# A change to a kernel

A Trainium2 kernel in Tile. Each change is traced through the code before it is run; then its result is given, and at the end why.

## The inputs

From the reference program:

~~~python
D_MODEL = 1024
BATCH = 1
SEQ = 256
DEPTH = 1
HEAD_DIM = 64
BRANCH_W = D_MODEL // 4
N_BRANCH = 4
N_HEADS = BRANCH_W // HEAD_DIM
SC_K = 3
SB_BLOCK = 128
SSM_GROUPS = 2
SSM_STATE = 64
SSM_CONV_K = 4
SSM_CHUNK = 256
SSM_CONV_DIM = BRANCH_W + 2 * SSM_GROUPS * SSM_STATE
MOBA_BLOCK = 256
MOBA_TOPK = 3
MOBA_QCHUNK = 128
SEQ_MULTIPLE = 256
FFN_HIDDEN = ((8 * D_MODEL + 3 * 256 - 1) // (3 * 256)) * 256
RMS_EPS = 1e-6
W_A_IN = 3 * BRANCH_W
W_B_IN = 3 * BRANCH_W
W_C_IN = BRANCH_W + SSM_CONV_DIM + N_HEADS
W_D_IN = 3 * BRANCH_W
W_G_IN = N_BRANCH * D_MODEL
IN_SPLITS = [W_A_IN, W_A_IN + W_B_IN, W_A_IN + W_B_IN + W_C_IN,
             W_A_IN + W_B_IN + W_C_IN + W_D_IN]
N_IN = W_A_IN + W_B_IN + W_C_IN + W_D_IN + W_G_IN
DEPTH_2 = 2
N_MIXERS = 2
RET_HEADS = 4
RET_QK_DIM = D_MODEL // RET_HEADS
RET_V_DIM = 2 * RET_QK_DIM
RET_QK_WIDTH = RET_HEADS * RET_QK_DIM
RET_V_WIDTH = RET_HEADS * RET_V_DIM
RET_IN_WIDTH = 2 * RET_QK_WIDTH + 2 * RET_V_WIDTH
def setup_inputs(seed=0):
    out = dict(first_inputs(seed))
    for name, value in second_inputs(seed + 1).items():
        if name != "x":
            out[name + "_2"] = value
    return out
def setup_inputs(seed=0):
    import zlib
    import numpy as np
    out = dict(_drawn_inputs(seed))
    spreads = {}
    factors = {}
    for name, (base, spread) in spreads.items():
        noise = np.random.default_rng([zlib.crc32(name.encode()), seed]).standard_normal(out[name].shape)
        drawn = base * np.exp(spread * noise) if base else spread * noise
        out[name] = __import__('jax').numpy.asarray(drawn.astype(out[name].dtype))
    for name, factor in factors.items():
        out[name] = (out[name] * factor).astype(out[name].dtype)
    return out
~~~

## The kernel

This version passes the check below. Parts that the changes do not touch are left out, as marked.

~~~python
from contextlib import ExitStack
import numpy as np
import concourse.bass as bass
import concourse.tile as tile
from concourse import mybir
from concourse._compat import with_exitstack
F32 = mybir.dt.float32
F32R = mybir.dt.float32r
I32 = mybir.dt.int32
AF = mybir.ActivationFunctionType
ALU = mybir.AluOpType
AX = mybir.AxisListType
P = 128
D = 1024
S = 256
KD = 8
FF = 2816
NFF = FF // P
E = 8
FE = 3584
NFE = FE // P
UN = 2048
UE = 42
EPS = 1e-6
NEG = -1.0e30
C_N1, C_N2, C_FG, C_MIX0, C_MIX1, C_FFN0, C_FFN1 = (8 * i for i in range(7))
C_SNG = 56
C_CA = 58
C_SCW = 64
C_SCB = 80
C_SD = 84
C_GN = 86
C_DTB = 102
C_ALOG = 106
C_RDL = 110
C_SMALL = 118
NCOL = 118 + 8 * 4 + 8 * 8
O_ID = 0
O_TLT = 128
O_IOTA = 256
O_BEF = 384
O_IO8 = 512
O_MD = 520
O_MS = 904
O_TLE = 1288
O_TGE = 1544
NCST = 1672
H_F2 = 2 * 134 + 1
@with_exitstack
def kernel_body(
    ctx: ExitStack,
    tc: tile.TileContext,
    xT_d: bass.AP,
    ws_d: bass.AP,
    cols_d: bass.AP,
    cst_d: bass.AP,
    rot_d: bass.AP,
    fnorm_d: bass.AP,
    out: bass.AP,
    stop: str = "",
    dbg: dict | None = None,
):
    nc = tc.nc
    NU = ws_d.shape[0]
    WB = 4
    HP = 300
    ZB = 1
    HU = UN // 2
    NRAW, R2N, R3N, R4N = 6, 4, 2, 1
    const = ctx.enter_context(tc.tile_pool(name="const", bufs=1))
    rawp = ctx.enter_context(tc.tile_pool(name="rawp", bufs=NRAW))
    wp = ctx.enter_context(tc.tile_pool(name="wp", bufs=WB))
    psp = ctx.enter_context(tc.tile_pool(name="psp", bufs=2, space=bass.MemoryType.PSUM))
    ctx.enter_context(tc.manual_schedule(engines={mybir.EngineType.PE, mybir.EngineType.SP}))
    def dump(name, ap):
        if dbg and name in dbg:
            nc.gpsimd.dma_start(dbg[name], ap.bitcast(F32) if ap.dtype != F32 else ap)
    raw = []
    wq = []
    nf = [0]
    def fetch(pool):
        if nf[0] < NU:
            t = pool.tile([P, UN], F32, tag="raw", name="raw")
            for h in range(2 if nf[0] == 0 else 1):
                n = HU if nf[0] == 0 else UN
                nc.sync.dma_start(t[:, h * n:(h + 1) * n], ws_d[nf[0]][:, h * n:(h + 1) * n])
                if nf[0] == 0 and h == 0:
                    for k in range(2, KD, 2):
                        nc.sync.dma_start(xT[:, k:k + 2], xT_d[:, k:k + 2])
            raw.append((t, pool))
            nf[0] += 1
    def more_room(name, n):
        pool = ctx.enter_context(tc.tile_pool(name=name, bufs=n))
        for _ in range(n):
            fetch(pool)
    half_ = [0, 0]
    def split(scales=None):
        if not raw or (half_[1] == H_F2 and scales is None):
            return
        half_[1] += 1
        r = raw[0][0][:, half_[0] * HU:(half_[0] + 1) * HU]
        wh = wp.tile([P, HU], F32R, tag="wh", name="wh")
        wl = wp.tile([P, HU], F32R, tag="wl", name="wl")
        if scales is None:
            nc.scalar.activation(out=wh, in_=r, func=AF.Copy)
            nc.vector.tensor_tensor(out=wl, in0=r, in1=wh.bitcast(F32), op=ALU.subtract)
        else:
            for t in range(2):
                o = slice(t * 512, t * 512 + 512)
                nc.scalar.activation(out=wh[:, o], in_=r[:, o], func=AF.Copy, scale=scales[:, t:t + 1])
                nc.vector.scalar_tensor_tensor(out=wl[:, o], in0=r[:, o], scalar=scales[:, t:t + 1],
                                               in1=wh[:, o].bitcast(F32), op0=ALU.mult, op1=ALU.subtract)
        wq.append((wh, wl))
        if half_[0]:
            fetch(raw.pop(0)[1])
        half_[0] ^= 1
    side = []
    def beside(gen, wait=1):
        side.append([wait, gen])
    def advance(item):
        try:
            item[0] = next(item[1]) or 1
        except StopIteration:
            side.remove(item)
    def finish_side():
        while side:
            for item in list(side):
                advance(item)
    def chain(*gens):
        for g in gens:
            yield from g()
    def half(ahead=True):
        for item in list(side):
            item[0] -= 1
            if item[0] <= 0:
                advance(item)
        if ahead:
            split()
        return wq.pop(0)
    def bank(tag="mm", shape=(P, 2, S)):
        return psp.tile(list(shape), F32, tag=tag, name=tag, bufs={"mm": 4, "sd": 2, "dn": 2}[tag])
    mm = nc.tensor.matmul
    def mm3T(ps, u, b, xh, xl, start, stop):
        wh, wl = u
        c = slice(b * P, (b + 1) * P)
        mm(ps, wh[:, c], xh, start=start, stop=False)
        mm(ps, wh[:, c], xl, start=False, stop=False)
        mm(ps, wl[:, c], xh, start=False, stop=stop)
    def unitT(xh, xl):
        ps = bank()
        for cb in range(2):
            u = half()
            for k in range(KD):
                mm3T(ps[:, cb], u, k, xh[:, k], xl[:, k], k == 0, k == KD - 1)
        return ps
    def unit_late(xh, xl, late=2):
        ps = [bank("mm", (P, S)) for _ in range(2)]
        us = []
        for cb in range(2):
            us.append(half())
            for k in range(KD - late):
                mm3T(ps[cb], us[cb], k, xh[:, k], xl[:, k], k == 0, False)
        for cb in range(2):
            for k in range(KD - late, KD):
                mm3T(ps[cb], us[cb], k, xh[:, k], xl[:, k], False, k == KD - 1)
        return ps
    def stripX(xh, xl, mid=None):
        pss = [bank("mm", (P, 512)) for _ in range(2)]
        for h in range(4):
            wh, wl = half()
            for t in range(2):
                ts_ = slice(t * P, (t + 1) * P)
                for kk in range(2):
                    k = 2 * h + kk
                    c = slice(kk * 512, (kk + 1) * 512)
                    mm(pss[t], xh[:, k, ts_], wh[:, c], start=k == 0, stop=False)
                    mm(pss[t], xl[:, k, ts_], wh[:, c], start=False, stop=False)
                    mm(pss[t], xh[:, k, ts_], wl[:, c], start=False, stop=k == KD - 1)
            if h == 1 and mid is not None:
                mid()
        return pss
    def bc2(ap):
        return ap.unsqueeze(1).to_broadcast([P, 2, S])
    xT = const.tile([P, KD, S], F32, name="xT")
    cols = const.tile([P, NCOL], F32, name="cols")
    cst = const.tile([P, O_MD], F32, name="cst")
    sm = ctx.enter_context(tc.tile_pool(name="sm", bufs=2))
    pd1 = ExitStack()
    D1 = pd1.enter_context(tc.tile_pool(name="D1", bufs=1))
    pa = ExitStack()
    A = pa.enter_context(tc.tile_pool(name="A", bufs=1))
    pm = ExitStack()
    M = pm.enter_context(tc.tile_pool(name="M", bufs=1))
    cstA = M.tile([P, NCST - O_MD], F32, name="cstA")
    nc.sync.dma_start(cols, cols_d)
    nc.sync.dma_start(xT[:, 0:2], xT_d[:, 0:2])
    for _ in range(2):
        fetch(rawp)
    nc.sync.dma_start(cst, cst_d[:, 0:O_MD])
    nc.sync.dma_start(cstA, cst_d[:, O_MD:NCST])
    for _ in range(NRAW - 2):
        fetch(rawp)
    ident = cst[:, O_ID:O_ID + P]
    tlt = cst[:, O_TLT:O_TLT + P]
    iota1 = cst[:, O_IOTA:O_IOTA + P]
    io8 = cst[:, O_IO8:O_IO8 + 8]
    before = cst[:, O_BEF:O_BEF + 2 * E * E].rearrange("p (a e f) -> p a e f", a=2, e=E)
    mdiag, mstrict, tle, tge = (cstA[:, o - O_MD:o - O_MD + n] for o, n in
                                ((O_MD, 384), (O_MS, 384), (O_TLE, 256), (O_TGE, P)))
    ones = const.tile([P, P], F32, name="ones")
    nc.vector.memset(ones, 1.0)
    def col(c, n=1):
        return cols[:, c:c + n]
    xh = const.tile([P, KD, S], F32R, name="xh")
    xl = const.tile([P, KD, S], F32R, name="xl")
    ss = const.tile([P, S], F32, name="ss")
    ss2 = D1.tile([P, S], F32, name="ss2")
    rrow2 = D1.tile([P, S], F32, name="rrow2")
    rcol = const.tile([P, 2], F32, name="rcol")
    rcol2 = const.tile([P, 2], F32, name="rcol2")
    gmix = const.tile([P, KD], F32, name="gmix")
    lg = const.tile([P, 8], F32, name="lg")
    def rsqrt(dst, var, n, scale):
        v, a = (sm.tile([P, n], F32, tag=f"rs{i}_{n}", name=f"rs{i}") for i in range(2))
        h = sm.tile([P, n], I32, tag=f"rsh_{n}", name="rsh")
        nc.vector.tensor_scalar(out=v, in0=var, scalar1=scale, scalar2=EPS, op0=ALU.mult, op1=ALU.add)
        nc.vector.tensor_scalar(out=h, in0=v.bitcast(I32), scalar1=1, scalar2=None, op0=ALU.logical_shift_right)
        y = sm.tile([P, n], F32, tag=f"rsy_{n}", name="rsy")
        nc.vector.tensor_scalar(out=y.bitcast(I32), in0=h, scalar1=-1.0, scalar2=float(0x5F3759DF), op0=ALU.mult, op1=ALU.add)
        for i in range(3):
            nc.vector.scalar_tensor_tensor(out=a, in0=y, scalar=-0.5, in1=y, op0=ALU.mult, op1=ALU.mult)
            nc.vector.tensor_tensor(out=a, in0=a, in1=v, op=ALU.mult)
            nc.vector.scalar_tensor_tensor(out=dst if i == 2 else y, in0=a, scalar=1.5, in1=y, op0=ALU.add, op1=ALU.mult)
    def log1p_exp(x, n):
        e, u, l, d, m = (sm.tile([P, n], F32, tag=f"sp{i}_{n}", name=f"sp{i}", bufs=1) for i in range(5))
# ... lines 236 to 238 left out
        nc.scalar.activation(out=l, in_=u, func=AF.Ln)
        nc.vector.tensor_scalar(out=d, in0=u, scalar1=-1.0, scalar2=None, op0=ALU.add)
        nc.vector.tensor_scalar(out=m, in0=d, scalar1=0.0, scalar2=None, op0=ALU.is_equal)
        nc.vector.tensor_tensor(out=d, in0=d, in1=m, op=ALU.add)
        nc.vector.reciprocal(out=d, in_=d)
        nc.vector.tensor_tensor(out=l, in0=l, in1=d, op=ALU.mult)
        nc.vector.tensor_tensor(out=l, in0=l, in1=m, op=ALU.add)
        nc.vector.tensor_tensor(out=l, in0=l, in1=e, op=ALU.mult)
        return l
    def colsum(ssum):
        ps = bank("sd", (P, 2, 2))
        for t in range(2):
            mm(ps[:, t], ssum[:, t * P:(t + 1) * P], ones[:, 0:2], start=True, stop=True)
        return ps[:, :, 0]
    def rms_col(dst, ssum):
        rsqrt(dst, colsum(ssum), 2, 1.0 / D)
    def to_row(srcs):
        ps = bank("sd", (P, len(srcs) * P))
        for i, c in enumerate(srcs):
            dg = sm.tile([P, P], F32, tag="dg", name="dg")
            nc.vector.tensor_scalar(out=dg, in0=ident, scalar1=c, scalar2=None, op0=ALU.mult)
            mm(ps[:, i * P:(i + 1) * P], ones, dg, start=True, stop=True)
        return ps
    def rms_row(dst, c):
        nc.vector.tensor_copy(out=dst, in_=to_row([c[:, 0:1], c[:, 1:2]]))
    def resplit(c, n, gcol, ssum=None, first=False):
        for j in range(c, c + n):
            g = gcol[:, j:j + 1]
            nc.scalar.activation(out=xh[:, j], in_=xT[:, j], func=AF.Copy, scale=g)
            nc.vector.scalar_tensor_tensor(out=xl[:, j], in0=xT[:, j], scalar=g, in1=xh[:, j].bitcast(F32),
                                           op0=ALU.mult, op1=ALU.subtract)
        if ssum is not None:
            sumsq(c, n, ssum, first)
    def sumsq(c, n, ssum, first, scale=None):
        for j in range(c, c + n):
            kw = {} if scale is None else {"scale": scale[:, j:j + 1]}
            if first and j == c:
                nc.scalar.activation(out=ssum, in_=xT[:, j], func=AF.Square, **kw)
            else:
                sq = sm.tile([P, S], F32, tag="sq", name="sq")
                nc.scalar.activation(out=sq, in_=xT[:, j], func=AF.Square, **kw)
                eng = nc.vector if j == KD - 1 else nc.gpsimd
                eng.tensor_tensor(out=ssum, in0=ssum, in1=sq, op=ALU.add)
    resplit(0, 2, col(C_N1, 8))
    split()
    for c in range(2, KD, 2):
        resplit(c, 2, col(C_N1, 8))
    for _ in range(WB - 2):
        split()
    sumsq(0, KD, ss, True)
    with pa:
        rrow = A.tile([P, S], F32, name="rrow")
        y4 = [(A.tile([P, 2, S], F32R, name=f"y{i}h"), A.tile([P, 2, S], F32R, name=f"y{i}l")) for i in range(4)]
        gate = A.tile([P, 4, 4, S], F32, name="gate")
        def evT(ps, name, out_ap=None):
            t = M.tile([P, 2, S], F32, name=name) if out_ap is None else out_ap
            nc.vector.tensor_tensor(out=t, in0=ps, in1=bc2(rrow), op=ALU.mult)
            return t
        def hilo(dst, j, src):
            h, l = dst
            nc.scalar.activation(out=h[:, j], in_=src, func=AF.Copy)
            nc.vector.tensor_tensor(out=l[:, j], in0=src, in1=h[:, j].bitcast(F32), op=ALU.subtract)
        xbc = M.tile([P, 2, 3 + S], F32, name="xbc")
        xc = M.tile([P, 4, S], F32, name="xc")
        cx = M.tile([P, 2, 2 + S], F32, name="cx")
        nc.gpsimd.memset(xbc[:, :, 0:3], 0.0)
        nc.gpsimd.memset(cx[:, :, 0:2], 0.0)
        wdt = M.tile([P, KD, 4], F32, name="wdt")
        nc.gpsimd.tensor_tensor(out=wdt, in0=col(C_SMALL, 32).rearrange("p (k c) -> p k c", c=4),
                                in1=col(C_N1, 8).unsqueeze(2).to_broadcast([P, KD, 4]), op=ALU.mult)
        tnegT = M.tile([P, 256], F32, name="tnegT")
        nc.gpsimd.tensor_scalar(out=tnegT, in0=tle, scalar1=-NEG, scalar2=NEG, op0=ALU.mult, op1=ALU.add)
        dtx = M.tile([P, 16], F32, name="dtx")
        scr = xT.rearrange("p a b -> p (a b)")
        T01 = ((0, slice(0, P)), (1, slice(P, 384)))
        def moba(j, qT, kT, vb):
# ... lines 315 to 320 left out
            p = M.tile([P, 2, 384], F32, tag="t3a", name="mb_p")
            mx = sm.tile([P, 2, 2], F32, tag="mb_m", name="mb_m")
            l = sm.tile([P, 2, 2], F32, tag="mb_l", name="mb_l")
# ... lines 324 to 341 left out
            pT = M.tile([P, 2, 384], F32, tag="t3b", name="mb_pT")
# ... lines 343 to 351 left out
        def av(j, w, vb, vo, dst):
            ps = bank("sd", (P, S))
            for e in range(2):
                o = slice(64 * e, 64 * e + 64)
                vc = slice(vo + j * P + 64 * e, vo + j * P + 64 * e + 64)
                mm(ps[o, 0:S], vb[:, 0, vc], w[:, e, 0:S], start=True, stop=False)
                mm(ps[o, P:S], vb[:, 1, vc], w[:, e, S:384], start=False, stop=True)
            hilo(dst, j, ps)
        def stick(j, qT, kT, vb):
            z = M.tile([P, 2, 384], F32, tag="t3a", name="sb_z")
            a = M.tile([P, 2, 384], F32, tag="t3b", name="sb_a")
# ... lines 363 to 384 left out
        def dt_proj():
            ps = bank("dn", (P, 2, 4))
            for t in range(2):
                for k in range(KD):
                    mm(ps[:, t], xT[:, k, t * P:(t + 1) * P], wdt[:, k], start=k == 0, stop=k == KD - 1)
            for t in range(2):
                nc.vector.scalar_tensor_tensor(out=dtx[:, 4 * t:4 * t + 4], in0=ps[:, t], scalar=rcol[:, t:t + 1],
                                               in1=col(C_DTB, 4), op0=ALU.mult, op1=ALU.add)
            nc.vector.tensor_copy(out=dtx[:, 8:16], in_=col(C_RDL, 8))
        def tap(dst, src, w):
            t = M.tile([P, S], F32, tag="tap", name="tap", bufs=2)
            nc.scalar.activation(out=t, in_=src, func=AF.Copy, scale=col(w))
            nc.gpsimd.tensor_tensor(out=dst, in0=dst, in1=t, op=ALU.add)
        def conv_s(b0):
            for b in (b0, b0 + 1):
                w = C_SCW + 4 * b
                nc.scalar.activation(out=xc[:, b], in_=xbc[:, b - b0, 3:3 + S], func=AF.Identity, scale=col(w + 3),
                                     bias=col(C_SCB + b))
                for i in range(3):
                    tap(xc[:, b], xbc[:, b - b0, i:i + S], w + i)
        def ssd(zT):
            lp = log1p_exp(dtx, 16)
            dt = M.tile([P, 2, 4], F32, name="dt")
            adt = M.tile([P, 2, 4], F32, name="adt")
            ea = sm.tile([P, 4], F32, tag="ea", name="ea", bufs=1)
# ... lines 410 to 416 left out
            adb = M.tile([P, 4, 2, P], F32, tag="s4", name="adb")
# ... lines 418 to 421 left out
            acs = M.tile([P, 2, 4], F32, name="acs")
# ... lines 423 to 470 left out
            s4 = M.tile([P, 4, S], F32, tag="s4", name="s4")
            yg, sq = s4[:, 0:2], s4[:, 2:4]
            for g in range(2):
                nc.vector.scalar_tensor_tensor(out=yg[:, g], in0=xc[:, g], scalar=col(C_SD + g), in1=ps[:, g],
                                               op0=ALU.mult, op1=ALU.add)
            nc.vector.tensor_tensor(out=yg, in0=yg, in1=zT, op=ALU.mult)
            nc.scalar.activation(out=sq, in_=yg, func=AF.Square)
            yield 2
            ps = bank("dn", (P, 4, 2))
            for g in range(2):
                for t in range(2):
                    mm(ps[:, 2 * g + t], sq[:, g, t * P:(t + 1) * P], ones[:, 0:2], start=True, stop=True)
            rg = sm.tile([P, 4], F32, tag="rg", name="rg", bufs=1)
            rsqrt(rg, ps[:, :, 0], 4, 1.0 / P)
# ... lines 485 to 491 left out
        def conva(bg):
            cv = M.tile([P, 2, S], F32, tag="xa", name="cv")
            for j in range(2):
                w = C_CA + 3 * j
                nc.gpsimd.tensor_scalar(out=cv[:, j], in0=cx[:, j, 2:2 + S], scalar1=col(w + 2), scalar2=None, op0=ALU.mult)
                for i in range(2):
                    tap(cv[:, j], cx[:, j, i:i + S], w + i)
            nc.gpsimd.tensor_tensor(out=cv, in0=cv, in1=bg, op=ALU.mult)
            for j in range(2):
                hilo(y4[0], j, cv[:, j])
# ... lines 502 to 507 left out
        vbd = M.tile([P, 2, 512], F32, name="vbd")
# ... lines 509 to 531 left out
        for i, n in enumerate(("ya", "yb", "yc", "yd")):
            dump(n, y4[i][0])
        pm.close()
        if stop == "A":
            return
        nc.sync.dma_start(xT, xT_d)
        B = pa.enter_context(tc.tile_pool(name="B", bufs=2))
        mh = B.tile([P, KD, S], F32R, name="mh", bufs=1)
        ml = B.tile([P, KD, S], F32R, name="ml", bufs=1)
        def branch(c, gt):
            u = half()
            tt = []
            for ip in range(2):
# ... lines 545 to 549 left out
                t = B.tile([P, 2, S], F32, tag=f"bt{ip}", name=f"bt{ip}")
                nc.vector.tensor_tensor(out=t, in0=ps, in1=gt[:, 2 * ip:2 * ip + 2], op=ALU.mult)
                tt.append(t)
            eng = nc.vector if c == KD - 1 else nc.gpsimd
            eng.tensor_tensor(out=tt[0], in0=tt[0], in1=tt[1], op=ALU.add)
            eng.tensor_tensor(out=tt[1][:, 0], in0=tt[0][:, 0], in1=tt[0][:, 1], op=ALU.add)
# ... lines 556 to 559 left out
        for c in range(4, KD, 2):
            gg = []
            for _ in range(2):
                g = B.tile([P, 4, S], F32, tag="gate2", name="gate2")
                for h in range(2):
                    ps = unitT(xh, xl)
                    nc.vector.tensor_tensor(out=g[:, 2 * h:2 * h + 2], in0=ps, in1=bc2(rrow), op=ALU.mult)
                    nc.scalar.activation(out=g[:, 2 * h:2 * h + 2], in_=g[:, 2 * h:2 * h + 2], func=AF.Sigmoid)
                gg.append(g)
            for i in range(2):
                branch(c + i, gg[i])
        for cc in range(4):
            c = 2 * cc
            if cc:
                pj = unitT(mh, ml)
                pj = [pj[:, 0], pj[:, 1]]
            else:
                pj = unit_late(mh, ml)
            for j in range(2):
                nc.vector.tensor_tensor(out=xT[:, c + j], in0=xT[:, c + j], in1=pj[j], op=ALU.add)
            resplit(c, 2, col(C_N2, 8), ss, c == 0)
        dump("x1", xT)
    if stop == "B":
        pd1.close()
        return
    def ffn(after):
        with ExitStack() as pf:
            H = pf.enter_context(tc.tile_pool(name="H", bufs=1))
            T = pf.enter_context(tc.tile_pool(name="T", bufs=2))
            rrow = H.tile([P, S], F32, name="rrow")
            hh = H.tile([P, NFF, S], F32R, name="hh")
            hl = H.tile([P, NFF, S], F32R, name="hl")
            def act(j, ps):
                t = T.tile([P, 2, S], F32, tag="t", name="t")
                nc.vector.tensor_tensor(out=t, in0=ps, in1=bc2(rrow), op=ALU.mult)
                s = T.tile([P, S], F32, tag="s", name="s")
                nc.scalar.activation(out=s, in_=t[:, 0], func=AF.Silu)
                eng = nc.vector if j == NFF - 1 else nc.gpsimd
                eng.tensor_tensor(out=s, in0=s, in1=t[:, 1], op=ALU.mult)
                nc.scalar.activation(out=hh[:, j], in_=s, func=AF.Copy)
                nc.vector.tensor_tensor(out=hl[:, j], in0=s, in1=hh[:, j].bitcast(F32), op=ALU.subtract)
            ps0 = unitT(xh, xl)
            rms_col(rcol, ss)
            ps1 = unitT(xh, xl)
            rms_row(rrow, rcol)
            act(0, ps0)
            act(1, ps1)
            for j in range(2, NFF):
                act(j, unitT(xh, xl))
            b = 0
            for c in range(KD):
                ps = bank("mm", (P, S))
                for j in range(NFF):
                    if b % 8 == 0:
                        u = half()
                    mm3T(ps, u, b % 8, hh[:, j], hl[:, j], j == 0, j == NFF - 1)
                    b += 1
                nc.vector.tensor_tensor(out=xT[:, c], in0=xT[:, c], in1=ps, op=ALU.add)
                after(c)
    nc.vector.tensor_tensor(out=gmix, in0=col(C_FG, 8), in1=col(C_MIX0, 8), op=ALU.mult)
    def after1(c):
        resplit(c, 1, gmix, ss, c == 0)
        sumsq(c, 1, ss2, c == 0, scale=col(C_FG, 8))
    ffn(after1)
    dump("x2", xT)
    if stop == "C":
        pd1.close()
        return
    with ExitStack() as pr:
        R = pr.enter_context(tc.tile_pool(name="R", bufs=1))
        R2 = pr.enter_context(tc.tile_pool(name="R2", bufs=2))
        rot = R.tile([P, 2, S], F32, name="rot")
        dtab = R2.tile([P, 2, 2, S], F32, tag="gs", name="dtab", bufs=1)
        nc.sync.dma_start(rot, rot_d[:, 0:2 * S].rearrange("p (a b) -> p a b", a=2))
        nc.sync.dma_start(dtab, rot_d[:, 2 * S:6 * S].rearrange("p (a b c) -> p a b c", a=2, b=2))
        yh = R.tile([P, 16, S], F32R, name="yh")
        yl = R.tile([P, 16, S], F32R, name="yl")
        dec = R.tile([P, 4, 2, S], F32, name="dec")
        sT = {}
        yn_t = {}
        def rowscale_cols():
            rms_col(rcol, ss)
            v = sm.tile([P, 2], F32, tag="rs_q2", name="rs_q2", bufs=1)
            nc.vector.tensor_tensor(out=v, in0=rcol, in1=rcol, op=ALU.mult)
            nc.vector.tensor_tensor(out=v, in0=v, in1=colsum(ss2), op=ALU.mult)
            rsqrt(rcol2, v, 2, 1.0 / D)
            nc.vector.tensor_tensor(out=rcol2, in0=rcol2, in1=rcol, op=ALU.mult)
        def rotate(ps, tag):
            a = R2.tile([P, 2, S], F32, tag="ra", name="ra", bufs=1)
            b = R2.tile([P, 2, S], F32, tag="rb", name="rb", bufs=1)
            o = R2.tile([P, 2, S], F32, tag=tag, name=tag)
            nc.vector.tensor_tensor(out=a, in0=ps, in1=bc2(rot[:, 0]), op=ALU.mult)
            nc.vector.tensor_tensor(out=b, in0=ps, in1=bc2(rot[:, 1]), op=ALU.mult)
            nc.gpsimd.tensor_tensor(out=o[:, 0], in0=a[:, 0], in1=b[:, 1], op=ALU.subtract)
            nc.gpsimd.tensor_tensor(out=o[:, 1], in0=b[:, 0], in1=a[:, 1], op=ALU.add)
            return o
        def scores(h, q, k):
            ps = bank("sd", (P, 2, S))
            for m in range(2):
                for x in range(2):
                    mm(ps[:, m], k[:, x, m * P:(m + 1) * P], q[:, x], start=x == 0, stop=x == 1)
            sT[h] = R2.tile([P, 2, S], F32, tag="sT", name="sT")
            nc.vector.scalar_tensor_tensor(out=sT[h].rearrange("p a b -> p (a b)"), in0=ps.rearrange("p a b -> p (a b)"),
                                           scalar=0.0625, in1=dec[:, h].rearrange("p a b -> p (a b)"),
                                           op0=ALU.mult, op1=ALU.mult)
            yield 1
        def ret_av(h, v):
            for t in range(2):
# ... lines 668 to 670 left out
                st = sm.tile([P, 6], F32, tag="bn", name="bn")
                mv = sm.tile([P, 2], F32, tag="mv", name="mv")
                r = sm.tile([P, 1], F32, tag="bnr", name="bnr")
# ... lines 674 to 676 left out
                yn = R2.tile([P, 512], F32, tag=f"yn{t}", name="yn")
# ... lines 678 to 694 left out
        def scores_av(h, q, k, v):
            yield from scores(h, q, k)
            yield from ret_av(h, v)
        def rows0():
            rms_row(rrow2, rcol2)
            nc.vector.tensor_tensor(out=rot, in0=rot, in1=bc2(rrow2), op=ALU.mult)
        for h in range(4):
            pq = unitT(xh, xl)
            if h == 0:
                rowscale_cols()
            else:
                q = rotate(pq, "q")
            pk = unitT(xh, xl)
            if h:
                k = rotate(pk, "k")
                beside(scores(h, q, k), 3)
            vps = stripX(xh, xl, mid=rows0 if h == 0 else None)
            if h == 0:
                q = rotate(pq, "q")
# ... lines 714 to 719 left out
            v = R2.tile([P, 2, 512], F32, tag="v", name="v", bufs=1)
            for t in range(2):
                nc.scalar.activation(out=v[:, t], in_=vps[t], func=AF.Copy, scale=rcol2[:, t:t + 1])
            if h:
                beside(ret_av(h, v), 2)
            else:
                beside(scores_av(h, q, k, v), 2)
            gps = stripX(xh, xl)
            gs = R2.tile([P, 2, 512], F32, tag="gs", name="gs", bufs=1)
            for t in range(2):
                nc.scalar.activation(out=gs[:, t], in_=gps[t], func=AF.Silu, scale=rcol2[:, t:t + 1])
                nc.vector.tensor_tensor(out=yn_t[h, t], in0=yn_t[h, t], in1=gs[:, t], op=ALU.mult)
            beside(ret_y(h), 2)
            if h == 1:
                rms_row(rrow2, rcol)
                for c in range(KD):
                    nc.vector.scalar_tensor_tensor(out=xT[:, c], in0=xT[:, c], scalar=col(C_FG + c), in1=rrow2,
                                                   op0=ALU.mult, op1=ALU.mult)
                dump("h0", xT)
        for c in range(KD):
            ps = bank("mm", (P, S))
            for j in range(16):
                if j % 8 == 0:
                    u = half()
                mm3T(ps, u, j % 8, yh[:, j], yl[:, j], j == 0, j == 15)
            nc.vector.tensor_tensor(out=xT[:, c], in0=xT[:, c], in1=ps, op=ALU.add)
            resplit(c, 1, col(C_FFN0, 8), ss, c == 0)
        dump("h1", xT)
    if stop == "D":
        pd1.close()
        return
    pd1.close()
    more_room("raw2p", R2N)
    ffn(lambda c: resplit(c, 1, col(C_MIX1, 8), ss, c == 0))
    dump("h2", xT)
    if stop == "E":
        return
    Q = ctx.enter_context(tc.tile_pool(name="Q", bufs=1))
    acc = Q.tile([P, 2, D], F32, name="acc")
    identr = Q.tile([P, P], F32R, name="identr")
    nc.gpsimd.tensor_copy(out=identr, in_=ident)
    wrg = Q.tile([P, KD, E], F32, name="wrg")
    nc.gpsimd.tensor_tensor(out=wrg, in0=col(C_SMALL + 32, 64).rearrange("p (k c) -> p k c", c=E),
                            in1=col(C_FFN1, 8).unsqueeze(2).to_broadcast([P, KD, E]), op=ALU.mult)
    th = xh.rearrange("p (t a) s -> p t (a s)", t=2)
    tl = xl.rearrange("p (t a) s -> p t (a s)", t=2)
    if R3N:
        more_room("raw3p", R3N)
    with ExitStack() as pn:
        N = pn.enter_context(tc.tile_pool(name="N", bufs=1))
        zh = N.tile([P, KD, S], F32R, name="zh")
        zl = N.tile([P, KD, S], F32R, name="zl")
        f1h, f1l = half()
        fg = {}
        FW = 258
        def along_d(g):
            f = fg[g] = [N.tile([P, 2, FW], F32R, tag=f"f{n}", name=f"f{n}", bufs=3) for n in "hl"]
# ... lines 777 to 787 left out
        def prod(dst, f, o, cs):
            for t in range(2):
                c = slice(t * 512 + cs * S, t * 512 + cs * S + S)
                mm(dst, f[0][:, t, o], f2h[:, c], start=t == 0, stop=False)
                mm(dst, f[1][:, t, o], f2h[:, c], start=False, stop=False)
                mm(dst, f[0][:, t, o], f2l[:, c], start=False, stop=t == 1)
        def along_s(g):
# ... lines 795 to 797 left out
            sn = N.tile([P, S], F32, tag="sn", name="sn", bufs=2)
            z = N.tile([P, 2, S], F32, tag="z", name="z", bufs=ZB)
# ... lines 800 to 820 left out
        for g in range(4):
            along_s(g)
        xg, xT_ = {}, [xT[:, j] for j in range(KD)]
        lps2 = [bank("sd", (P, E)) for _ in range(2)]
        def to_tok(src, c, tag):
            ps = bank(tag, (P, 2, S))
            for t in range(2):
                for b in range(2):
                    nc.tensor.transpose(ps[:, t, b * P:(b + 1) * P], src[c + b][:, t * P:(t + 1) * P], ident)
            return ps, slice(c * P, c * P + S)
        def logits(c):
            for t in range(2):
                for k in (c, c + 1):
                    mm(lps2[t], xT[:, k, t * P:(t + 1) * P], wrg[:, k], start=k == 0, stop=k == KD - 1)
        def tokens(c):
            ps, o = to_tok(xg, c, "dn")
            nc.scalar.activation(out=th[:, :, o], in_=ps, func=AF.Copy)
            nc.vector.tensor_tensor(out=tl[:, :, o], in0=ps, in1=th[:, :, o].bitcast(F32), op=ALU.subtract)
        def tok_gen(c):
            logits(c)
            tokens(c)
            yield 1
        for cc in range(4):
            ps = unit_late(zh, zl) if cc == 0 else unitT(zh, zl)
            c = 2 * cc
            for j in range(2):
                nc.vector.tensor_tensor(out=xT[:, c + j], in0=xT[:, c + j], in1=ps[:, j] if cc else ps[j], op=ALU.add)
            for j in (c, c + 1):
                xg[j] = N.tile([P, S], F32, tag="xg", name="xg", bufs=3)
                nc.scalar.activation(out=xg[j], in_=xT[:, j], func=AF.Copy, scale=col(C_FFN1 + j))
            sumsq(c, 2, ss, c == 0)
            if cc < 2:
                beside(tok_gen(c), 2)
        dump("h3", xT)
        if stop == "F":
            finish_side()
# ... lines 857 to 860 left out
        pos = Q.tile([P, 2, E], F32, name="pos")
        L = Q.tile([P, 2, E], F32, name="L")
        cnt = Q.tile([P, 2, E], F32, name="cnt")
        both = Q.tile([P, 2, E], F32, name="both")
        dif = N.tile([P, 2, E, E], F32, tag="sn", name="dif", bufs=2)
        cmpt = N.tile([P, 2, E, 2, E], F32, tag="z", name="cmpt", bufs=ZB)
# ... lines 867 to 891 left out
    gts = Q.tile([P, 2, E], F32, name="gts")
    ovi = Q.tile([P, 2], I32, name="ovi")
    def weights_of_tokens():
        sel = [Q.tile([P, 2, E], F32, name=f"sel{i}") for i in range(2)]
        w12 = [Q.tile([P, 2], F32, name=f"w{i}") for i in range(2)]
        tmp = Q.tile([P, 2, E], F32, name="tmp8")
        for i in range(2):
            nc.vector.tensor_scalar(out=sel[i], in0=cnt, scalar1=float(i), scalar2=None, op0=ALU.is_equal)
            nc.vector.tensor_tensor(out=tmp, in0=sel[i], in1=L, op=ALU.mult)
            nc.vector.tensor_reduce(out=w12[i], in_=tmp, axis=AX.X, op=ALU.add)
        nc.vector.tensor_tensor(out=w12[1], in0=w12[1], in1=w12[0], op=ALU.subtract)
        nc.vector.tensor_tensor(out=w12[1], in0=w12[1], in1=rcol, op=ALU.mult)
        nc.scalar.activation(out=w12[1], in_=w12[1], func=AF.Exp)
        nc.vector.tensor_scalar(out=w12[0], in0=w12[1], scalar1=1.0, scalar2=None, op0=ALU.add)
        nc.vector.reciprocal(out=w12[0], in_=w12[0])
        nc.vector.tensor_tensor(out=w12[1], in0=w12[1], in1=w12[0], op=ALU.mult)
        for i in range(2):
            nc.vector.tensor_tensor(out=sel[i], in0=sel[i], in1=w12[i].unsqueeze(2).to_broadcast([P, 2, E]), op=ALU.mult)
        nc.vector.tensor_tensor(out=gts, in0=sel[0], in1=sel[1], op=ALU.add)
        ovf = Q.tile([P, 2], F32, name="ovf")
        nc.vector.tensor_scalar(out=tmp, in0=pos, scalar1=float(P), scalar2=None, op0=ALU.is_gt)
        nc.vector.tensor_reduce(out=ovf, in_=tmp, axis=AX.X, op=ALU.add)
        ps = bank("sd", (P, 2))
        mm(ps, ones, ovf, start=True, stop=True)
        nc.vector.tensor_copy(out=ovi, in_=ps)
    if R4N:
        more_room("raw4p", R4N)
    with ExitStack() as pe:
        G = pe.enter_context(tc.tile_pool(name="G", bufs=1))
        G2 = pe.enter_context(tc.tile_pool(name="G2", bufs=2))
        def gather(posc):
            so = G2.tile([P, 2, P], F32R, tag="so", name="so")
            for t in range(2):
                nc.vector.tensor_scalar(out=so[:, t], in0=iota1, scalar1=posc(t), scalar2=None, op0=ALU.is_equal)
            ex = G.tile([P, 2, KD, P], F32R, tag="ex", name="ex")
            sot = G2.tile([P, 2, P], F32R, tag="sot", name="sot")
            rs = G2.tile([P, 1], F32, tag="rsl", name="rsl")
            def tokens_of(hf):
                ps = bank("sd", (P, 4, P))
                for b in range(4):
                    c = slice((4 * hf + b) * P, (4 * hf + b + 1) * P)
                    for i, (src, t) in enumerate(((th, 0), (th, 1), (tl, 0), (tl, 1))):
                        mm(ps[:, b], src[:, t, c], so[:, t], start=i == 0, stop=i == 3)
                ks = slice(4 * hf, 4 * hf + 4)
                nc.scalar.activation(out=ex[:, 0, ks], in_=ps, func=AF.Copy)
                nc.vector.tensor_tensor(out=ex[:, 1, ks], in0=ps, in1=ex[:, 0, ks].bitcast(F32), op=ALU.subtract)
            def rest():
                ps = bank("sd", (P, 2 * P + 2))
                for t in range(2):
                    mm(ps[:, t * P:(t + 1) * P], so[:, t], identr, start=True, stop=True)
                for t in range(2):
                    mm(ps[:, 2 * P:2 * P + 1], so[:, t].bitcast(F32), rcol[:, t:t + 1], start=t == 0, stop=t == 1)
                nc.vector.tensor_copy(out=rs, in_=ps[:, 2 * P:2 * P + 1])
                nc.vector.tensor_copy(out=sot.rearrange("p a b -> p (a b)"), in_=ps[:, 0:2 * P])
            return ex, sot, rs, [lambda: tokens_of(0), lambda: tokens_of(1), rest]
        def experts(ex, rs, half_fn, hooks=None):
            eh, el = ex[:, 0], ex[:, 1]
            pd = [bank("dn", (P, 512)) for _ in range(2)]
            n = [0]
            sg, hq, ht = {}, {}, {}
            def nexth():
                if hooks and n[0] in hooks:
                    hooks[n[0]]()
                n[0] += 1
                return half_fn()
            def strip(mid=None):
                ps = bank("mm", (P, 512))
                for h in range(4):
                    if h == 2 and mid is not None:
                        mid()
                    wh, wl = nexth()
                    for kk in range(2):
                        k = 2 * h + kk
                        c = slice(kk * 512, (kk + 1) * 512)
                        mm(ps, eh[:, k], wh[:, c], start=k == 0, stop=False)
                        mm(ps, el[:, k], wh[:, c], start=False, stop=False)
                        mm(ps, eh[:, k], wl[:, c], start=False, stop=k == KD - 1)
                return ps
            def gate_strip(s, mid=None):
                ps = strip(mid)
                sg[s] = G2.tile([P, 512], F32, tag="sg", name="sg")
                nc.scalar.activation(out=sg[s], in_=ps, func=AF.Silu, scale=rs)
            def up_strip(s):
                ps = strip()
                hq[s] = G2.tile([P, 512], F32, tag="h", name="h")
                nc.vector.scalar_tensor_tensor(out=hq[s], in0=ps, scalar=rs, in1=sg[s], op0=ALU.mult, op1=ALU.mult)
            def turn(s):
                ps = bank("sd", (P, 4, P))
                for b in range(4):
                    nc.tensor.transpose(ps[:, b], hq[s][:, b * P:(b + 1) * P], ident)
                hh = G2.tile([P, 4, P], F32R, tag="hth", name="hth")
                hl = G2.tile([P, 4, P], F32R, tag="htl", name="htl")
                nc.scalar.activation(out=hh, in_=ps, func=AF.Copy)
                nc.vector.tensor_tensor(out=hl, in0=ps, in1=hh.bitcast(F32), op=ALU.subtract)
                ht[s] = (hh, hl)
            def down(s, mid=None):
                hh, hl = ht[s]
                for b in range(4):
                    if b == 2 and mid is not None:
                        mid()
                    wh, wl = nexth()
                    first, last_ = s == 0 and b == 0, s == 6 and b == 3
                    for hf in range(2):
                        c = slice(hf * 512, hf * 512 + 512)
                        mm(pd[hf], hh[:, b], wh[:, c], start=first, stop=False)
                        mm(pd[hf], hl[:, b], wh[:, c], start=False, stop=False)
                        mm(pd[hf], hh[:, b], wl[:, c], start=False, stop=last_)
            gate_strip(0)
            up_strip(0)
            for s in range(1, 7):
                gate_strip(s, lambda: turn(s - 1))
                up_strip(s)
                down(s - 1, (lambda: turn(6)) if s == 6 else None)
            down(6)
            return pd
        def result(pd):
            r = []
            for hf in range(2):
                yh = G2.tile([P, 512], F32R, tag="hth", name="yh")
                yl = G2.tile([P, 512], F32R, tag="htl", name="yl")
                nc.scalar.activation(out=yh, in_=pd[hf], func=AF.Copy)
                nc.vector.tensor_tensor(out=yl, in0=pd[hf], in1=yh.bitcast(F32), op=ALU.subtract)
                r.append((yh, yl))
            return r
        def combine(res, sot, gcol, hfs=range(2)):
            for hf in hfs:
                yh, yl = res[hf]
                for t in range(2):
                    ps = bank("sd", (P, 512))
                    mm(ps, sot[:, t], yh, start=True, stop=False)
                    mm(ps, sot[:, t], yl, start=False, stop=True)
                    o = slice(hf * 512, hf * 512 + 512)
                    nc.vector.scalar_tensor_tensor(out=acc[:, t, o], in0=ps, scalar=gcol(t), in1=acc[:, t, o],
                                                   op0=ALU.mult, op1=ALU.add)
        def gath(e):
            return gather(lambda t: pos[:, t, e:e + 1])
        fn = xT.rearrange("p a b -> p (a b)")[:, 0:D]
        nxt = gath(0)
        nxt[3][0]()
        nxt[3][1]()
        finish_rms()
        last = None
        for e in range(E):
            ex, sot, rs, _ = nxt
            if last:
                hooks = {4: lambda a=last: combine(*a, (0,)), 8: lambda a=last: combine(*a, (1,))}
            else:
                hooks = {1: nxt[3][2], 4: weights_of_tokens}
            if e + 1 < E:
                nxt = gath(e + 1)
                hooks.update(zip((77, 79, 81), nxt[3]))
            pd = experts(ex, rs, half, hooks)
            last = (result(pd), sot, lambda t, e=e: gts[:, t, e:e + 1])
            if e == 0:
                nc.sync.dma_start(fn, fnorm_d)
                n_over = [nc.values_load(ovi[0:1, t:t + 1], min_val=0, max_val=2 * S) for t in range(2)]
                dump("gts", gts)
                dump("pos", pos)
        combine(*last)
        with tc.tile_pool(name="O", bufs=1) as O:
            ecur = O.tile([P, E], F32, name="ecur")
            emask = O.tile([P, E], F32, name="emask")
            epos = O.tile([P, 2], F32, name="epos")
            egts = O.tile([P, 2], F32, name="egts")
            etmp = O.tile([P, 2, E], F32, name="etmp")
            with tc.If(n_over[0] + n_over[1] > 0):
                nc.vector.tensor_copy(out=ecur, in_=io8)
                with tc.For_i(0, E, 1) as ev:
                    nc.vector.tensor_scalar(out=emask, in0=ecur, scalar1=-8.0, scalar2=None, op0=ALU.is_equal)
                    for src, dst in ((pos, epos), (gts, egts)):
                        nc.vector.tensor_tensor(out=etmp, in0=src, in1=emask.unsqueeze(1).to_broadcast([P, 2, E]), op=ALU.mult)
                        nc.vector.tensor_reduce(out=dst, in_=etmp, axis=AX.X, op=ALU.add)
                    nc.vector.tensor_scalar(out=epos, in0=epos, scalar1=float(-P), scalar2=None, op0=ALU.add)
                    cnt_ = [0]
                    cur_ = []
                    def ohalf():
                        i, h = divmod(cnt_[0], 2)
                        if h == 0:
                            t = rawp.tile([P, UN], F32, tag="raw", name="oraw")
                            nc.sync.dma_start(t, ws_d[bass.ds(ev * UE + (NU - E * UE + i), 1)].rearrange("a p n -> p (a n)"))
                            cur_[:] = [t]
                        r = cur_[0][:, h * HU:(h + 1) * HU]
                        wh = wp.tile([P, HU], F32R, tag="wh", name="owh")
                        wl = wp.tile([P, HU], F32R, tag="wl", name="owl")
                        nc.scalar.activation(out=wh, in_=r, func=AF.Copy)
                        nc.vector.tensor_tensor(out=wl, in0=r, in1=wh.bitcast(F32), op=ALU.subtract)
                        cnt_[0] += 1
                        return wh, wl
                    oex, osot, ors, steps = gather(lambda t: epos[:, t:t + 1])
                    for f in steps:
                        f()
                    combine(result(experts(oex, ors, ohalf)), osot, lambda t: egts[:, t:t + 1])
                    nc.vector.tensor_scalar(out=ecur, in0=ecur, scalar1=-1.0, scalar2=None, op0=ALU.add)
        v4 = Q.tile([P, 2, 2], F32, name="v4")
        v = Q.tile([P, 2], F32, name="fv")
        r = Q.tile([P, 2], F32, name="fr")
        for hf in range(2):
            o = slice(hf * 512, hf * 512 + 512)
            for t in range(2):
                sq = G2.tile([P, 512], F32, tag="h", name="sqf")
                nc.vector.scalar_tensor_tensor(out=sq, in0=acc[:, t, o], scalar=1.0, in1=acc[:, t, o], op0=ALU.mult,
                                               op1=ALU.mult, accum_out=v4[:, t, hf:hf + 1])
                nc.gpsimd.tensor_tensor(out=acc[:, t, o], in0=acc[:, t, o], in1=fn[:, o], op=ALU.mult)
        nc.vector.tensor_tensor(out=v, in0=v4[:, :, 0], in1=v4[:, :, 1], op=ALU.add)
        rsqrt(r, v, 2, 1.0 / D)
        for hf in range(2):
            o = slice(hf * 512, hf * 512 + 512)
            for t in range(2):
                if t:
                    nc.scalar.activation(out=acc[:, t, o], in_=acc[:, t, o], func=AF.Copy, scale=r[:, t:t + 1])
                else:
                    nc.vector.tensor_scalar(out=acc[:, t, o], in0=acc[:, t, o], scalar1=r[:, t:t + 1], scalar2=None, op0=ALU.mult)
                nc.sync.dma_start(out[t * P:(t + 1) * P, o], acc[:, t, o])
def _T2(blocks):
    a = np.stack(blocks)
    n = a.shape[0] // 16
    return np.ascontiguousarray(a.reshape(n, 16, P, P).transpose(0, 2, 1, 3)).reshape(n, P, UN)
def _wT(W, cbs):
    return _T2([W[k * P:(k + 1) * P, c:c + P] for c in cbs for k in range(W.shape[0] // P)])
def _wX(W, c0s):
    o = []
    for c in c0s:
        a = W[:, c:c + 512].reshape(-1, 4, P, 512)
        o.append(np.ascontiguousarray(a.transpose(0, 2, 1, 3)).reshape(-1, P, UN))
    return np.concatenate(o)
def _fourier():
    i = np.arange(256)
    ang = 2.0 * np.pi * ((i[:, None] * i[None, :]) % 256) / 256.0
    c, s = np.cos(ang), np.sin(ang)
    u = np.zeros((P, UN), np.float64)
    for k in range(2):
        r = slice(k * P, (k + 1) * P)
# ... lines 1124 to 1129 left out
def pack(inputs):
# ... lines 1131 to 1141 left out
    def gates(cs):
        parts.append(_wT(w, [og + i * D + c * P for c in cs for i in range(4)]))
    def branches(cs):
        parts.append(_T2([wb[i, k * P:(k + 1) * P, c * P:(c + 1) * P] for c in cs for i in range(4) for k in range(2)]))
# ... lines 1146 to 1158 left out
    parts.append(_wT(f["ret_w_out_2"][0], range(0, D, P)))
    dg, du = f["dense_w_gate_2"][0], f["dense_w_up_2"][0]
    parts.append(_T2([m[k * P:(k + 1) * P, j * P:(j + 1) * P] for j in range(NFF) for m in (dg, du) for k in range(KD)]))
    parts.append(_wT(f["dense_w_down_2"][0], range(0, D, P)))
    parts.append(_fourier())
# ... lines 1164 to 1166 left out
    for e in range(E):
        g, u = f["moe_w_gate_2"][0, e], f["moe_w_up_2"][0, e]
        dn = np.ascontiguousarray(f["moe_w_down_2"][0, e].reshape(14, 2, P, D).transpose(0, 2, 1, 3)).reshape(14, P, UN)
        for s in range(7):
            parts.append(_wX(g, [512 * s]))
# ... lines 1172 to 1177 left out
    def put(c, v):
        a = np.asarray(v).reshape(-1, P).T
        cols[:, c:c + a.shape[1]] = a
# ... lines 1181 to 1222 left out
    for m in range(2):
        d = n[None, :] - (m * P + i)[:, None]
        rot[:, (2 + m) * S:(3 + m) * S] = np.maximum(d, 0)
        rot[:, (4 + m) * S:(5 + m) * S] = np.maximum(-d, 0)
    xT = np.ascontiguousarray(f["x"][0].T.reshape(KD, P, S).transpose(1, 0, 2))
    fnorm = np.ascontiguousarray(np.broadcast_to(f["final_norm_2"], (P, D)))
    return {"xT": xT, "ws": ws, "cols": cols, "cst": cst, "rot": rot, "fnorm": fnorm}
def kernel(**inputs):
    import concourse.bacc as _bacc
# ... lines 1232 to 1235 left out
    for name, a in pack(inputs).items():
        arrays[f"in_{name}_dram"] = a
        args.append(nc.dram_tensor(f"in_{name}_dram", a.shape, mybir.dt.from_np(a.dtype), kind="ExternalInput").ap())
    args.append(nc.dram_tensor("out_0_dram", (S, D), F32, kind="ExternalOutput").ap())
# ... lines 1240 to 1244 left out
~~~

## The check

Each version is built for the chip and then run in the instruction-level simulator with its race detector on. The run must end, and the outputs must be finite and agree with the reference within bounds. A version can fail by a data race, a semaphore race, a deadlock, NaN or inf, wrong values, a read of memory that it has not written, or a refusal by the build. The simulator fills memory that was never written with NaN and refuses most reads of bytes that still belong to an earlier tile. Tile gives a tile its slot at its first write; tiles of one tag take their slots in the order in which the code first writes them, while other ready work may be reordered; a deadlock over slots is found when the kernel is built.

## Change 1, to the kernel above

~~~diff
--- before.py
+++ after.py
@@ -66,7 +66,7 @@
     HP = 300
     ZB = 1
     HU = UN // 2
-    NRAW, R2N, R3N, R4N = 6, 4, 2, 1
+    NRAW, R2N, R3N, R4N = 6, 4, 2, 2
     const = ctx.enter_context(tc.tile_pool(name="const", bufs=1))
     rawp = ctx.enter_context(tc.tile_pool(name="rawp", bufs=NRAW))
     wp = ctx.enter_context(tc.tile_pool(name="wp", bufs=WB))
@@ -80,15 +80,18 @@
     nf = [0]
     def fetch(pool):
         if nf[0] < NU:
-            t = pool.tile([P, UN], F32, tag="raw", name="raw")
-            for h in range(2 if nf[0] == 0 else 1):
-                n = HU if nf[0] == 0 else UN
+            t = pool if isinstance(pool, bass.AP) else pool.tile([P, UN], F32, tag="raw", name="raw")
+            ends = nf[0] in (0, NU - 1)
+            for h in range(2 if ends else 1):
+                n = HU if ends else UN
                 nc.sync.dma_start(t[:, h * n:(h + 1) * n], ws_d[nf[0]][:, h * n:(h + 1) * n])
                 if nf[0] == 0 and h == 0:
                     for k in range(2, KD, 2):
                         nc.sync.dma_start(xT[:, k:k + 2], xT_d[:, k:k + 2])
             raw.append((t, pool))
             nf[0] += 1
+        elif isinstance(pool, bass.AP):
+            nc.sync.dma_start(pool[:, 0:D], fnorm_d)
     def more_room(name, n):
         pool = ctx.enter_context(tc.tile_pool(name=name, bufs=n))
         for _ in range(n):
@@ -185,6 +188,8 @@
     cols = const.tile([P, NCOL], F32, name="cols")
     cst = const.tile([P, O_MD], F32, name="cst")
     sm = ctx.enter_context(tc.tile_pool(name="sm", bufs=2))
+    pt = ExitStack()
+    TMP = pt.enter_context(tc.tile_pool(name="TMP", bufs=2, side="right"))
     pd1 = ExitStack()
     D1 = pd1.enter_context(tc.tile_pool(name="D1", bufs=1))
     pa = ExitStack()
@@ -255,7 +260,7 @@
     def to_row(srcs):
         ps = bank("sd", (P, len(srcs) * P))
         for i, c in enumerate(srcs):
-            dg = sm.tile([P, P], F32, tag="dg", name="dg")
+            dg = TMP.tile([P, P], F32, tag="dg", name="dg")
             nc.vector.tensor_scalar(out=dg, in0=ident, scalar1=c, scalar2=None, op0=ALU.mult)
             mm(ps[:, i * P:(i + 1) * P], ones, dg, start=True, stop=True)
         return ps
@@ -275,7 +280,7 @@
             if first and j == c:
                 nc.scalar.activation(out=ssum, in_=xT[:, j], func=AF.Square, **kw)
             else:
-                sq = sm.tile([P, S], F32, tag="sq", name="sq")
+                sq = TMP.tile([P, S], F32, tag="sq", name="sq")
                 nc.scalar.activation(out=sq, in_=xT[:, j], func=AF.Square, **kw)
                 eng = nc.vector if j == KD - 1 else nc.gpsimd
                 eng.tensor_tensor(out=ssum, in0=ssum, in1=sq, op=ALU.add)
@@ -581,6 +586,7 @@
         dump("x1", xT)
     if stop == "B":
         pd1.close()
+        pt.close()
         return
     def ffn(after):
         with ExitStack() as pf:
@@ -624,6 +630,7 @@
     dump("x2", xT)
     if stop == "C":
         pd1.close()
+        pt.close()
         return
     with ExitStack() as pr:
         R = pr.enter_context(tc.tile_pool(name="R", bufs=1))
@@ -747,6 +754,7 @@
         dump("h1", xT)
     if stop == "D":
         pd1.close()
+        pt.close()
         return
     pd1.close()
     more_room("raw2p", R2N)
@@ -914,8 +922,12 @@
         ps = bank("sd", (P, 2))
         mm(ps, ones, ovf, start=True, stop=True)
         nc.vector.tensor_copy(out=ovi, in_=ps)
+    pt.close()
     if R4N:
         more_room("raw4p", R4N)
+    xT_flat = xT.rearrange("p a b -> p (a b)")
+    fetch(xT_flat)
+    fn = xT_flat[:, 0:D]
     with ExitStack() as pe:
         G = pe.enter_context(tc.tile_pool(name="G", bufs=1))
         G2 = pe.enter_context(tc.tile_pool(name="G2", bufs=2))
@@ -969,11 +981,11 @@
                 return ps
             def gate_strip(s, mid=None):
                 ps = strip(mid)
-                sg[s] = G2.tile([P, 512], F32, tag="sg", name="sg")
+                sg[s] = G2.tile([P, 512], F32, tag="sg", name="sg", bufs=1)
                 nc.scalar.activation(out=sg[s], in_=ps, func=AF.Silu, scale=rs)
             def up_strip(s):
                 ps = strip()
-                hq[s] = G2.tile([P, 512], F32, tag="h", name="h")
+                hq[s] = G2.tile([P, 512], F32, tag="h", name="h", bufs=1)
                 nc.vector.scalar_tensor_tensor(out=hq[s], in0=ps, scalar=rs, in1=sg[s], op0=ALU.mult, op1=ALU.mult)
             def turn(s):
                 ps = bank("sd", (P, 4, P))
@@ -1025,7 +1037,6 @@
                                                    op0=ALU.mult, op1=ALU.add)
         def gath(e):
             return gather(lambda t: pos[:, t, e:e + 1])
-        fn = xT.rearrange("p a b -> p (a b)")[:, 0:D]
         nxt = gath(0)
         nxt[3][0]()
         nxt[3][1]()
@@ -1043,7 +1054,6 @@
             pd = experts(ex, rs, half, hooks)
             last = (result(pd), sot, lambda t, e=e: gts[:, t, e:e + 1])
             if e == 0:
-                nc.sync.dma_start(fn, fnorm_d)
                 n_over = [nc.values_load(ovi[0:1, t:t + 1], min_val=0, max_val=2 * S) for t in range(2)]
                 dump("gts", gts)
                 dump("pos", pos)
@@ -1088,7 +1098,7 @@
         for hf in range(2):
             o = slice(hf * 512, hf * 512 + 512)
             for t in range(2):
-                sq = G2.tile([P, 512], F32, tag="h", name="sqf")
+                sq = G2.tile([P, 512], F32, tag="h", name="sqf", bufs=1)
                 nc.vector.scalar_tensor_tensor(out=sq, in0=acc[:, t, o], scalar=1.0, in1=acc[:, t, o], op0=ALU.mult,
                                                op1=ALU.mult, accum_out=v4[:, t, hf:hf + 1])
                 nc.gpsimd.tensor_tensor(out=acc[:, t, o], in0=acc[:, t, o], in1=fn[:, o], op=ALU.mult)
~~~

### Trace

1. The diff, hunk by hunk.
- `R4N` goes from 1 to 2, so `raw4p` has two 8192-byte slots.
- `fetch` accepts a `bass.AP` as destination. It splits unit NU-1 into two DMAs as well as unit 0, and once the units run out an AP destination receives `fnorm_d`.
- New pool `TMP` (bufs=2, `side="right"`) takes over tags `dg` and `sq` from `sm`.
- `pt.close()` is added at stops B, C and D, and before `raw4p`.
- `xT_flat` is made, `fetch(xT_flat)` is called and `fn` becomes a slice of it.
- Tags `sg` and `h` (the latter also for `sqf`) drop to bufs=1.
- The old `fn` definition and the old `fnorm_d` DMA after expert 0 are removed.

2. Destination shape. `xT` is [128, 8, 256] F32, flattened to 2048 columns = UN, 8192 bytes. A weight unit is [P, UN] F32, so it fills `xT` exactly. `split` slices `[:, 0:1024]` and `[:, 1024:2048]`, both in range. `rearrange` and slicing are documented as yielding an AP, while a tile pool is not one, so the `isinstance` test picks the right arm. For `xT_flat` the `raw` entry is `(xT_flat, xT_flat)`, and a later pop calls `fetch(xT_flat)` again.

3. Does the FIFO stay consistent? Near the experts the list holds 6+4+2+2 pool units, then the `xT` unit: 15 entries. `raw.append` and `nf[0] += 1` happen together, so unit order equals list order. Each second-half split pops the head and refetches into that owner. For a head of `xT`, the ACT and DVE reads of both halves come before the DMA in program order. Tile's access history makes the DMA wait for them. The following unit's reads are likewise ordered behind its DMA. Order holds for first, middle and last trips.

4. Unit NU-1. With `ends` true, `n = HU`, h = 0 and 1 write columns 0:1024 and 1024:2048. The inner `nf[0] == 0 and h == 0` stays false, so `xT_d` is not reloaded. Full coverage, no unwritten bytes.

5. Is `fnorm_d` loaded exactly once, and late enough? When `nf[0] == NU`, popping a pool entry does nothing. Popping the `xT` entry issues `nc.sync.dma_start(pool[:, 0:D], fnorm_d)`, and nothing is appended, so it cannot recur. Is that pop certain? The `xT` slot is refetched while units remain, so its last unit is one of the last 15. Expert 7 consumes 84 halves = 42 units, and `half` splits ahead until `raw` is empty, so every entry is popped. The load replaces columns 0:1024 only after both halves were read by `split`. The readers of `fn` are the closing `gpsimd.tensor_tensor` calls, traced later. Closed by that pop.

6. Could the overflow loop overwrite `fn`? `ohalf` calls `rawp.tile` and never `fetch`, so `xT` is untouched there. `experts` receives `ohalf` as `half_fn`, which does not call `split`.

7. Who still reads `xT` as the residual when `fetch(xT_flat)` is issued? The last printed readers are `logits`, the residual adds, the copies into `xg` and `sumsq`, all inside the N block. After it, `gather` reads `th`, `tl`, which are views of `xh`, `xl`; `rest` reads `rcol`; `weights_of_tokens` reads `cnt`, `L`, `rcol`, `pos`; `combine` reads and writes `acc`. None reads `xT`. The lines that fill `acc` and define `finish_rms` are not printed. A side generator still reading `xT` inside expert 0 would break this, but no printed line shows one. Left as the main uncertainty.

8. Can SP block for ever? SP keeps program order. The new DMA waits for the old `xT` readers, all earlier in the printed order and fed by weights whose DMAs were queued before it. The `raw4p` DMAs wait for N tiles. The last TMP users are `sumsq` additions into `ss`, which need no later DMA. No cycle appears.

9. TMP after closing. `dg` is used through `to_row` and `rms_row`, `sq` through `sumsq`. Printed calls after `pt.close()`: none; `rsqrt`, also in the final norm, uses `sm`. `rms_col` goes through `colsum`, which uses PSUM only. The right side is a separate stack as requested, so closing D1, pa, M, R or N on the left is not out of order, and `pt` can close while Q is open. Total bytes in earlier phases are unchanged, since 2·512 + 2·1024 = 3072 only moved.

10. `sg` with one slot. `gate_strip(0)` writes, `up_strip(0)` reads, then `gate_strip(1)` takes the slot. For s=6, `up_strip(6)` reads before the next expert's `gate_strip(0)`. Only one value is live.

11. `h` with one slot. `up_strip(0)` writes; `gate_strip(1, turn(0))` transposes it; `up_strip(1)` writes. Middle: `turn(2)` runs in `gate_strip(3)`, before `up_strip(3)`. Last: `up_strip(6)` writes after `turn(5)`, and `turn(6)` sits in `down(5)`, before the next expert's `up_strip(0)`. PE traces each transpose before the strip whose eviction needs the slot, so no slot deadlock. `sqf` is written four times with no reader; each reuse is ordered on the same slot, and both users of the tag say bufs=1.

12. Space in the expert phase, bytes per partition, rounding tiles to 32.
- const: 3·8192 + 864 + 2080 + 512 + 1024 + 128 = 29184.
- rawp 49152, wp 2·4·4096 = 32768, raw2p 32768, raw3p 16384, raw4p 16384.
- sm printed tags: 256 + 256 + 320 + 128 + 32 + 32 + 192 + 32 = 1248.
- Q printed: 8192 + 512 + 256 + 256 + 64 + 32 + 128 + 64 + 64 + 32 + 96 = 9696.
- G and G2: 8192 + 2048 + 2048 + 64 + 2048 + 2048 + 4096 + 4096 = 24640.
- O: 192.
The sum is 212416. The Trainium skill's SBUF page gives 224 KiB minus 16 KiB scratch, about 208 KiB (about 212,800). So about 400 bytes stay free, less whatever unprinted `sm` and `Q` tiles take. The change adds 8192 and removes 3072 + 4096, a net 1024. Printed lines fit, closely.

13. Removed DMA and its waits. The old `fnorm_d` load after expert 0 had to wait for old `xT` readers; the new one waits for the last split reads. `values_load(ovi...)` does not depend on it. `acc`, `gts` and `pos` are unaffected.

14. Operand legality. ACT copy and DVE subtract from SBUF F32 into F32R tiles are the same forms as for pool units. The added DMAs are plain HWDGE F32 to F32 copies over 128 partitions.

15. Weighing. No printed line yields a fault. The riskiest new access is the weight DMA into `xT`; printed residual readers all precede it, and the final `fn` load is closed by the single pop with `nf[0] == NU`. The risks left are a build refusal from the margin of about 400 bytes and an unprinted late `xT` reader. The forecast is a pass.

Verdict before the run: it passes the check (chance of passing: 80 in 100).

### Result

The version passed the check.

## Why change 1 passed

A near version deadlocked:

~~~text
DeadlockException: Deadlock detected!
Tile oraw_18881 (needed by I-18797, BassTileConditionalBlock from kernel.py::1065) is waiting for a slot of tag 'raw' of pool 'rawp' (bufs=6); only 1 of that tag's slots is held (by fn_18771), but this control-flow block can't start until as many are free as its body uses.
If the tiles on a line above must be live at the same time, raise bufs= for their tag or give some of them another tag.
  line 1248, in kernel: with _tile.TileContext(nc) as tc:
~~~

From that version to this one:

~~~diff
--- before.py
+++ after.py
@@ -67,5 +67,5 @@
     ZB = 1
     HU = UN // 2
-    NRAW, R2N, R3N, R4N = 6, 4, 2, 1
+    NRAW, R2N, R3N, R4N = 6, 4, 2, 2
     const = ctx.enter_context(tc.tile_pool(name="const", bufs=1))
     rawp = ctx.enter_context(tc.tile_pool(name="rawp", bufs=NRAW))
@@ -91,4 +91,6 @@
             raw.append((t, pool))
             nf[0] += 1
+        elif isinstance(pool, bass.AP):
+            nc.sync.dma_start(pool[:, 0:D], fnorm_d)
     def more_room(name, n):
         pool = ctx.enter_context(tc.tile_pool(name=name, bufs=n))
@@ -924,5 +926,7 @@
     if R4N:
         more_room("raw4p", R4N)
-    fetch(xT.rearrange("p a b -> p (a b)"))
+    xT_flat = xT.rearrange("p a b -> p (a b)")
+    fetch(xT_flat)
+    fn = xT_flat[:, 0:D]
     with ExitStack() as pe:
         G = pe.enter_context(tc.tile_pool(name="G", bufs=1))
@@ -978,9 +982,9 @@
             def gate_strip(s, mid=None):
                 ps = strip(mid)
-                sg[s] = G2.tile([P, 512], F32, tag="sg", name="sg")
+                sg[s] = G2.tile([P, 512], F32, tag="sg", name="sg", bufs=1)
                 nc.scalar.activation(out=sg[s], in_=ps, func=AF.Silu, scale=rs)
             def up_strip(s):
                 ps = strip()
-                hq[s] = G2.tile([P, 512], F32, tag="h", name="h")
+                hq[s] = G2.tile([P, 512], F32, tag="h", name="h", bufs=1)
                 nc.vector.scalar_tensor_tensor(out=hq[s], in0=ps, scalar=rs, in1=sg[s], op0=ALU.mult, op1=ALU.mult)
             def turn(s):
@@ -1054,6 +1058,4 @@
                 dump("gts", gts)
                 dump("pos", pos)
-        fn = rawp.tile([P, UN], F32, tag="raw", name="fn")[:, 0:D]
-        nc.sync.dma_start(fn, fnorm_d)
         combine(*last)
         with tc.tile_pool(name="O", bufs=1) as O:
@@ -1097,5 +1099,5 @@
             o = slice(hf * 512, hf * 512 + 512)
             for t in range(2):
-                sq = G2.tile([P, 512], F32, tag="h", name="sqf")
+                sq = G2.tile([P, 512], F32, tag="h", name="sqf", bufs=1)
                 nc.vector.scalar_tensor_tensor(out=sq, in0=acc[:, t, o], scalar=1.0, in1=acc[:, t, o], op0=ALU.mult,
                                                op1=ALU.mult, accum_out=v4[:, t, hf:hf + 1])
~~~

The easiest place to break is where `fn` lives. The `tc.If` body calls `ohalf`, which takes `rawp.tile(... tag="raw" ...)` from six slots.

The near version put `fn` in that tag with `fn = rawp.tile([P, UN], F32, tag="raw", name="fn")[:, 0:D]`. It is read only after the block, by `in1=fn[:, o]`. The message says one slot is held by `fn_18771`, and that the block cannot start until as many slots are free as its body uses. That rule comes from the message. With bufs=6 and one held, five can be free. That the body uses all six is inferred from the refusal.

Here `fn = xT_flat[:, 0:D]` is a view of a `const` tile, so it holds no `raw` slot. The six `rawp` units are drained by expert 7, since `half` keeps splitting until `raw` is empty.

The view is safe because `raw` is a FIFO. The `xT` entry is among the last 15, and its final pop finds `nf[0] == NU` and runs `nc.sync.dma_start(pool[:, 0:D], fnorm_d)`. That pop follows `split`'s reads of both halves, and Tile orders the DMA behind them. Nothing is appended afterwards, and `ohalf` never calls `fetch`, so `fn` stays intact until the final norm.

On a chip. No chip run of this version is shown, and a pass in the simulator leaves that open.

The trace in hindsight. The forecast was right. Step 5 decided it: one pop with `nf[0] == NU` loads `fnorm_d` after the last split reads. Step 6 quoted `rawp.tile` in `ohalf` but asked only about overwriting `fn`; it did not ask whether all six `raw` slots are free when the `tc.If` starts, which is the near version's fault. The sums in step 12 recount to 212416 and leave about 400 bytes. The pass settles the space doubt, which rested on unprinted `sm` and `Q` tiles, and in this simulator the doubt of steps 7 and 8 about a late `xT` reader in left-out lines. Step 9 relied on the unseen `finish_rms` and on a guess about `side="right"`; the build accepted both.

To carry over. When a buffer that must outlive a `tc.If` is moved, check whether its new home is a slot of a tag that the block's body also allocates, and count the slots free at the block's start. When it reuses a streaming buffer, find the single pop after which nothing else writes it.
